# A change to a kernel

A Trainium2 kernel in raw Bass. Each change is traced through the code before it is run; then its result is given, and at the end why.

## The inputs

From the reference program:

~~~python
D_MODEL = 2048
BATCH = 1
SEQ = 256
DEPTH = 2
GRID_W = 64
N_MEM = 256
EPS = 1e-6
RW_HEADS = 16
RW_HEAD = 64
RW_WIDTH = RW_HEADS * RW_HEAD
W_LORA = 64
A_LORA = 64
V_LORA = 32
G_LORA = 160
RW_GN_EPS = 64e-5
AT_HEADS = 16
AT_KV_HEADS = 4
AT_HEAD = 64
AT_Q = AT_HEADS * AT_HEAD
AT_KV = AT_KV_HEADS * AT_HEAD
Q_BLOCK = 128
ROPE_THETA = 10000.0
X_HEADS = 4
X_HEAD = 128
X_WIDTH = X_HEADS * X_HEAD
D_FF = -(-8 * D_MODEL // (3 * 256)) * 256
RW_COLS = 3 * RW_WIDTH + 2 * W_LORA + 2 * A_LORA + G_LORA
AT_COLS = AT_Q + 2 * AT_KV
GATE_COLS = 2 * D_MODEL
IN_COLS = RW_COLS + AT_COLS + GATE_COLS
kernel_name = "bidir_rwkv7_axial_gqa_hybrid"
~~~

The reference program's inputs, by name, type and shape:

~~~text
x: float32 [1, 256, 2048]
mem: float32 [1, 256, 2048]
n_mix_pre: float32 [2, 2048]
n_mix_post: float32 [2, 2048]
n_x_pre: float32 [2, 2048]
n_x_post: float32 [2, 2048]
n_ffn_pre: float32 [2, 2048]
n_ffn_post: float32 [2, 2048]
n_mem: float32 [2, 2048]
w_in: float32 [2, 2048, 9120]
rw_mu_prev: float32 [2, 3488]
rw_mu_next: float32 [2, 3488]
rw_w0: float32 [2, 2, 1024]
rw_w_up: float32 [2, 2, 64, 1024]
rw_a0: float32 [2, 2, 1024]
rw_a_up: float32 [2, 2, 64, 1024]
rw_g_up: float32 [2, 160, 1024]
rw_v0: float32 [1, 1024]
rw_v_down: float32 [1, 1024, 32]
rw_v_up: float32 [1, 32, 1024]
rw_k_k: float32 [2, 1024]
rw_k_a: float32 [2, 1024]
rw_r_k: float32 [2, 16, 64]
rw_ln_w: float32 [2, 1024]
rw_ln_b: float32 [2, 1024]
w_rw_out: float32 [2, 1024, 2048]
at_q_norm: float32 [2, 64]
at_k_norm: float32 [2, 64]
w_at_out: float32 [2, 1024, 2048]
w_o: float32 [2, 2048, 2048]
x_wq: float32 [2, 2048, 512]
x_wkv: float32 [2, 2048, 1024]
x_wo: float32 [2, 512, 2048]
ffn_wg: float32 [2, 2048, 5632]
ffn_wu: float32 [2, 2048, 5632]
ffn_wd: float32 [2, 5632, 2048]
~~~

## The kernel

This version passes the check below. Parts that the changes do not touch are left out, as marked.

~~~python
from contextlib import ExitStack, contextmanager
import numpy as np
# ... lines 3 to 8 stand in the diff
P = 128
D_MODEL, SEQ, DEPTH, N_MEM = 2048, 256, 2, 256
GRID_W = 64
EPS = 1e-6
RW_HEADS, HEAD = 16, 64
RW_WIDTH = RW_HEADS * HEAD
W_LORA = A_LORA = 64
V_LORA, G_LORA = 32, 160
# ... lines 17 to 20 left out
X_HEADS, X_HEAD = 4, 128
X_WIDTH = X_HEADS * X_HEAD
D_FF = -(-8 * D_MODEL // (3 * 256)) * 256
LORA_COLS = 2 * W_LORA + 2 * A_LORA + G_LORA
RW_COLS = 3 * RW_WIDTH + LORA_COLS
AT_COLS = AT_Q + 2 * AT_KV
DECAY = float(np.exp(-0.5))
# ... lines 28 to 35 stand in the diff
CHUNK = 64
NCH = SEQ // CHUNK
FF_PARTS = (16, 16, 12)
LORA_W = (P, P, P, LORA_COLS - 3 * P)
# ... lines 40 to 88 left out
    tok = np.arange(SEQ)
# ... lines 90 to 95 left out
class Tally:
    def __init__(self, sem, scale=1):
        self.sem, self.count, self.loop, self.scale = sem, 0, None, scale
    def at(self, back=0):
        n = (self.count - back) * self.scale
        return n if self.loop is None else self.loop[0] * (self.loop[1] * self.scale) + n
    def next(self, n=1):
        self.count += n
        return self.at()
class Banks:
    def __init__(self, tally, drained):
        self.tally, self.drained = tally, drained
# ... lines 108 to 115 left out
def repeat(eng, times, per):
    start = {t: t.count for t in per}
    with eng.Fori(0, times) as i:
        for t, n in per.items():
            t.loop = (i, n)
        yield i
        for t, n in per.items():
            assert t.count - start[t] == n, (t.sem, t.count - start[t], n)
    for t, n in per.items():
        t.loop = None
        t.count = start[t] + times * n
def encoder_kernel(nc, a, out):
    with ExitStack() as ctx:
        def sb(name, shape):
# ... lines 130 to 146 stand in the diff
        cols = sb("cols", [P, DEPTH, N_COLS])
        cols_mix = sb("cols_mix", [P, DEPTH, 28])
        cols_ka = sb("cols_ka", [P, DEPTH, PAIRS])
        vdown = sb("vdown", [P, PAIRS, V_LORA])
        stat = sb("stat", [P, 64])
# ... lines 152 to 158 stand in the diff
            v = arena[:, off:off + n]
            if len(shape) == 1:
                return v
            return v.rearrange(f"p ({' '.join(names)}) -> p {' '.join(names)}", **dict(zip(names, shape)))
# ... lines 163 to 174 left out
        x_y = view(11776, X_HEADS, SEQ)
# ... lines 176 to 185 left out
        OFF = {32: view(13312, 2, NCH, P),
# ... lines 187 to 218 left out
        Uc = sb("Uc", [P, 2, HEAD])
        St = sb("St", [P, 2, HEAD])
# ... lines 221 to 227 stand in the diff
        work = psum[:, 4:8, :]
        gate_acc = psum[:, 6:8, :]
# ... lines 230 to 244 left out
        s_mem_free = sem("tok_buf_free_for_mem")
        s_gain = sem("gain_row_landed")
        s_gain_free = sem("gain_row_free")
        s_lw = sem("lora_weights_landed")
# ... lines 249 to 254 stand in the diff
        s_gate = sem("gate_unit_emptied")
        s_x_idle = sem("x_idle_from_vector")
        s_x_saved = sem("x_saved_in_dram")
        s_x_back = sem("x_back_in_place")
        s_rows_free = sem("unit_rows_transposed")
# ... lines 260 to 268 left out
        s_for_pe = sem("vector_result_for_tensor")
        s_for_act = sem("vector_result_for_scalar")
        s_from_act = sem("scalar_result_for_vector")
        s_out = sem("output_stored")
        w_in = a["w_in"]
# ... lines 274 to 280 stand in the diff
        def _(sp):
            slab = Tally(s_used)
            sp.dma_start(const[:, :], a["shape_constants"]).then_inc(s_const, 16)
            sp.dma_start(x, a["x"].rearrange("b (t p) d -> p (b t) d", p=P)).then_inc(s_x, 16)
            def load(src, note=False):
                slot = slab.count % RING
                if slab.count >= RING:
                    sp.wait_ge(s_used, slab.at(RING - 1))
                    if note:
                        sp.sem_inc(s_asked, 1)
                slab.next()
                for dst, part in src(ring[:, slot]):
# ... lines 293 to 353 stand in the diff
            sp.dma_start(out.rearrange("b (t p) d -> p (b t) d", p=P), x).then_inc(s_x, 16)
            sp.wait_ge(s_x, 32)
        @block.gpsimd
        def _(pool):
# ... lines 358 to 435 left out
                    pool.dma_start(gain_row, a[name][l].partition_broadcast(P)).then_inc(s_gain, 16)
# ... lines 437 to 442 stand in the diff
            gate = Tally(s_gate)
            gate.next()
            full = Tally(s_full)
            for_pe = Tally(s_for_pe)
            lw = Tally(s_lw, 16)
            scan = Banks(Tally(s_sfull), s_sdrained)
# ... lines 449 to 487 stand in the diff
            def fill(products, aligned=False):
                b = full.count % 4
                if full.count >= 4:
                    pe.wait_ge(s_drained, full.at(3))
                last = products(work[:, b, :])
                n = 1 + (-(full.count + 1) % 4 if aligned else 0)
                last.then_inc(s_full, n)
                full.next(n)
                return full.at()
            def have(n):
                pe.wait_ge(s_drained, n)
            def transpose_unit(ub, tiles, lag, aligned=False):
                pe.wait_ge(s_emptied, emptied.at(lag))
                for b0 in range(0, len(tiles), 2):
                    def go(bank):
                        for j, w in enumerate(tiles[b0:b0 + 2]):
                            for tok in range(TOK):
                                c0 = (b0 + j) * P
                                last = nc.tensor.transpose(bank[0:w, j * SEQ + tok * P:j * SEQ + (tok + 1) * P],
                                                           rows[:, ub, tok, c0:c0 + w], ident)
                        return last
                    fill(go, aligned and b0 + 2 >= len(tiles))
            def transpose_tok(n_src=TOK):
                for tok in range(TOK):
                    pe.wait_ge(s_for_pe, for_pe.next())
                    for g in range(KD // 4):
                        def go(bank):
                            for j in range(4):
# ... lines 516 to 524 stand in the diff
                pe.wait_ge(s_sdrained[b], free)
# ... lines 526 to 548 left out
            for l in range(DEPTH):
                for g in range(2):
                    n = GROUP_ROWS[g]
# ... lines 552 to 569 stand in the diff
                    fill(lambda bank: nc.tensor.matmul(bank, head_ones, sq_tmp, start=True, stop=True))
                    pe.wait_ge(s_for_pe, for_pe.next())
# ... lines 572 to 593 left out
                if l:
                    pe.wait_ge(s_for_pe, for_pe.next())
                    def low(bank):
                        for j in range(PAIRS):
                            last = nc.tensor.matmul(bank[0:V_LORA, 0:SEQ], vdown[:, j, :], v_all[:, j, :],
                                                    start=j == 0, stop=j == PAIRS - 1)
                        return last
# ... lines 601 to 607 stand in the diff
                        for _ in range(n):
                            next(beside, None)
                    pe.wait_ge(s_lw, lw.next(7 if l else 6))
# ... lines 611 to 737 left out
                    def y_turn(bank):
                        for c2 in range(NCH // 2):
                            two_chunks = Yc[:, 2 * c2:2 * c2 + 2, :].rearrange("p c n -> p (c n)")
                            last = nc.tensor.transpose(bank[:, c2 * P:(c2 + 1) * P], two_chunks, ident)
# ... lines 742 to 761 stand in the diff
                    def go(bank):
# ... lines 763 to 768 left out
                for b2 in range(2):
                    def go(bank):
                        for j in range(2):
                            for st in range(2):
                                b = 2 * b2 + j
# ... lines 774 to 802 stand in the diff
                    rows_free.next()
                act.wait_ge(s_used, slab.next(nslab))
                nc.scalar.activation(rows[:, ub, :, 0:width], acc[:, ub, :, 0:width], ACT.Copy).then_inc(s_emptied, 1)
# ... lines 806 to 845 left out
            scan = Banks(Tally(s_sfull), s_sdrained)
            act_bank = [0]
            act.sem_inc(s_gate, 1)
            for l in range(DEPTH):
                act.wait_ge(s_mem, 16 * (l + 1))
# ... lines 851 to 868 stand in the diff
                    exps(HEAD ** -0.5)
                act.wait_ge(s_for_act, for_act.next())
# ... lines 871 to 874 left out
                nc.scalar.activation(lora_in[0:32, 2, 1, :], low_in[0:32, 3, :], ACT.Sigmoid).then_inc(s_from_act, 1)
# ... lines 876 to 882 stand in the diff
                        nc.scalar.activation(tmp2[:, :], tmp2[:, :], ACT.Sigmoid)
                    nc.scalar.activation(sig, sig, ACT.Sigmoid).then_inc(s_from_act, 1)
# ... lines 885 to 923 left out
                    for n in range(NCH):
                        bank = sbank()
                        sdrain(nc.scalar.activation(Wc[:, :, :].rearrange("p d n -> p (d n)"), bank[:, 0:P], ACT.Copy))
                        skip(3 if n < NCH - 1 else 2)
                    root(stat[:, 8:12])
# ... lines 929 to 969 stand in the diff
            for_pe = Tally(s_for_pe)
            for_act = Tally(s_for_act)
            from_act = Tally(s_from_act)
            gain = Tally(s_gain, 16)
            scan = Banks(Tally(s_sfull), s_sdrained)
# ... lines 975 to 980 left out
            def own(ins):
                ins.then_inc(s_dve, 1)
                dve.wait_ge(s_dve, step.next())
# ... lines 984 to 989 left out
            def act_result():
                dve.wait_ge(s_from_act, from_act.next())
            def bank():
                b = full.count % 4
                dve.wait_ge(s_full, full.next())
                return work[:, b, :]
            def drain(ins, n=1, wait=False, aligned=False):
                if aligned:
                    pad = -full.count % 4
                    full.next(pad)
                    n += pad
                ins.then_inc(s_drained, n)
                drained.next(n)
                if wait:
                    dve.wait_ge(s_drained, drained.at())
# ... lines 1005 to 1014 left out
            def skipped():
                b, free = scan.now()
                scan.tally.next()
# ... lines 1018 to 1023 stand in the diff
                act_result()
                act_result()
# ... lines 1026 to 1032 left out
            def turned_rows(gains=None):
                for tok in range(TOK):
                    for g in range(KD // 4):
# ... lines 1036 to 1044 stand in the diff
                    dve.wait_ge(s_x_back, 16 * (l + 1))
# ... lines 1046 to 1049 left out
            def nudge_act():
                dve.sem_inc(s_for_act, 1)
                for_act.next()
# ... lines 1053 to 1076 left out
            for l in range(DEPTH):
                dve.sem_inc(s_mem_free, 1)
                dve.wait_ge(s_mem, 16 * (l + 1))
# ... lines 1080 to 1087 stand in the diff
                        V.tensor_copy(memk[:, 2 * b:2 * b + 1, :], src[:, 0:1, :]).then_inc(s_rows_free, 1)
                        drain(V.tensor_copy(memk[:, 2 * b + 1:2 * b + 2, :], src[:, 1:2, :]))
# ... lines 1090 to 1097 left out
                def shifted(src, t, w, mix, prev, nxt):
                    dst = t
# ... lines 1100 to 1107 stand in the diff
                                k = u * 4 + b * 2 + j
                                zt = streams[:, 0:5:2, k * SEQ:(k + 1) * SEQ]
# ... lines 1110 to 1112 left out
                                ins = shifted(src[:, j * SEQ:(j + 1) * SEQ], zt[:, i, :], P, mx[:, bass.ts(i, 1)], pv[:, bass.ts(i, 1)], nx[:, bass.ts(i, 1)])
                                if j:
# ... lines 1115 to 1120 stand in the diff
                        k = 24 + 2 * b + j
                        w = LORA_W[2 * b + j]
                        ins = shifted(src[0:w, j * SEQ:(j + 1) * SEQ], low_in[0:w, k - 24, :], w, cols_mix[0:w, l, k:k + 1],
                                      col(l, "rw_mu_prev", k)[0:w], col(l, "rw_mu_next", k)[0:w])
                        if j:
                            drain(ins, wait=True)
# ... lines 1127 to 1132 stand in the diff
                        if b or u == 2:
                            V.tensor_copy(dst[:, 0:1, :], src[:, 0:SEQ].rearrange("p (j n) -> p j n", j=1)).then_inc(s_rows_free, 1)
                            drain(V.tensor_copy(dst[:, 1:2, :], src[:, SEQ:2 * SEQ].rearrange("p (j n) -> p j n", j=1)), wait=True, aligned=u == 2)
# ... lines 1136 to 1141 stand in the diff
                    to_pe(V.tensor_tensor(flat(sq_tmp), qi, qi, ALU.mult))
                    src = bank()
                    ins = V.tensor_scalar(flat(rt_tmp), src, 1.0 / HEAD, EPS, ALU.mult, ALU.add)
# ... lines 1145 to 1181 left out
                with repeat(dve, PAIRS, {scan.tally: PER_PAIR, for_pe: 4, for_act: 5, from_act: 3, step: N_STEP[l]}) as i:
# ... lines 1183 to 1331 left out
                    while scan.tally.count - start < PER_PAIR:
                        b, read = scan.now()
# ... lines 1334 to 1350 stand in the diff
                dve.sem_inc(s_x_idle, 1)
                for tok in range(TOK):
# ... lines 1353 to 1362 stand in the diff
                        V.tensor_copy(x_q[:, 2:3, :], src[:, 0:1, :]).then_inc(s_rows_free, 1)
                        drain(V.tensor_copy(x_q[:, 3:4, :], src[:, 1:2, :]), aligned=True)
                    else:
                        drain(V.tensor_copy(x_q[:, 0:2, :], src))
# ... lines 1367 to 1373 stand in the diff
                turned_rows(colv(l, "n_ffn_pre", KD))
# ... lines 1375 to 1406 stand in the diff
    return l * UNITS + n
# ... lines 1408 to 1427 left out
~~~

## The check

Each version is built for the chip and then run in the instruction-level simulator with its race detector on. The run must end, and the outputs must be finite and agree with the reference within bounds. A version can fail by a data race, a semaphore race, a deadlock, NaN or inf, wrong values, a read of memory that it has not written, or a refusal by the build. The simulator fills memory that was never written with NaN and refuses most reads of bytes that still belong to an earlier tile. The race detector takes semaphore waits and drains, with what follows from them, as order. Queue order serves between TensorE's matmuls and transposes, except in the row-tile case below; on another engine it does not order a compute instruction's write after an earlier compute instruction's read, whatever the distance. It also counts as data races, when nothing orders them, two engines on one PSUM bank and 32-partition quadrant, reads included; two matmuls from different row tiles of one tiling mode into one bank and quadrant; and two Pool instructions in which different Q7 cores both read or both write the same 16 partitions, the cores being counted from each operand's start partition. A wait on an engine's compute instruction covers its earlier compute instructions. Most reads of SBUF or PSUM bytes last written under another tensor's name are refused, padding included.

## Change 1, to the kernel above

~~~diff
--- before.py
+++ after.py
@@ -3,6 +3,7 @@
 import concourse.bass as bass
 from concourse import mybir
 F32 = mybir.dt.float32
+F32R = mybir.dt.float32r
 ALU = mybir.AluOpType
 ACT = mybir.ActivationFunctionType
 AX_X = mybir.AxisListType.X
@@ -28,8 +29,8 @@
 TOK = SEQ // P
 KD = D_MODEL // P
 UNIT = 512
-SLAB_K = 2
-RING = 4
+RING = 8
+AHEAD = 6
 PAIRS = RW_HEADS // 2
 SCAN_BANKS = 6
 PER_PAIR = 54
@@ -130,17 +131,23 @@
             return ctx.enter_context(nc.sbuf_tensor("sb_" + name, shape, F32))
         def sem(name):
             return ctx.enter_context(nc.semaphore(name))
+        with ExitStack() as places:
+            ring_parts, opT_parts, arena_parts, streams_parts, y_at_parts = (
+                places.enter_context(nc.sbuf_tensor(f"sb_{name}_parts", shape, F32R))
+                for name, shape in (("ring", [P, RING, UNIT]), ("opT", [P, KD, SEQ]), ("arena", [P, 14336]),
+                                    ("streams", [P, 5, D_MODEL]), ("y_at", [P, PAIRS, SEQ])))
+        ring = sb("ring", [P, RING, UNIT])
+        opT = sb("opT", [P, KD, SEQ])
+        arena = sb("arena", [P, 14336])
         streams = sb("streams", [P, 5, D_MODEL])
+        y_at = sb("y_at", [P, PAIRS, SEQ])
         x = streams[:, 1:5:2, :]
         tok_buf = sb("tok_buf", [P, TOK, D_MODEL])
-        opT = sb("opT", [P, KD, SEQ])
-        ring = sb("ring", [P, RING, SLAB_K, UNIT])
         rows = sb("rows", [P, 2, TOK, UNIT])
         r_all, k_all, v_all = (streams[:, b, :].rearrange("p (i n) -> p i n", i=PAIRS) for b in (0, 2, 4))
         y_rw = r_all
         low_in = sb("low_in", [P, 4, SEQ])
         v_first = sb("v_first", [P, PAIRS, SEQ])
-        y_at = sb("y_at", [P, PAIRS, SEQ])
         memk = sb("memk", [P, X_HEADS, N_MEM])
         memv = sb("memv", [P, TOK, X_WIDTH])
         const = sb("const", [P, N_CONST])
@@ -152,7 +159,6 @@
         lora_w = sb("lora_w", [P, 4, P])
         lora_in = sb("lora_in", [P, 3, 2, SEQ])
         v_low = lora_in[32:32 + V_LORA, 2, 1, :]
-        arena = sb("arena", [P, 14336])
         def view(off, *shape):
             n = int(np.prod(shape))
             names = "abcd"[:len(shape)]
@@ -221,7 +227,24 @@
         prow = view(0, DEPTH, 2, P)
         junk = view(0, D_MODEL)
         gain_row = view(2048, D_MODEL)
-        hidT = view(4096, 16, SEQ)
+        tiles8 = lambda t: t.rearrange("p (k n) -> p k n", n=SEQ)
+        ring_high = arena_parts[:, 4096:8192].rearrange("p (s n) -> p s n", s=RING)
+        ring_high_f32 = arena[:, 4096:8192].rearrange("p (s n) -> p s n", s=RING)
+        op_high, op_high_f32 = tiles8(arena_parts[:, 8192:12288]), tiles8(arena[:, 8192:12288])
+        xy_low = tiles8(arena_parts[:, 11776:12800])
+        hid_high = [tiles8(streams_parts[:, 0, :]), tiles8(streams_parts[:, 2, :])]
+        hid_high_f32 = [tiles8(streams[:, 0, :]), tiles8(streams[:, 2, :])]
+        hid_low = [tiles8(streams_parts[:, 4, :]), y_at_parts[:, :, :]]
+        def operand(k):
+            return op_high[:, k, :], opT_parts[:, k, :]
+        def y_rw_operand(k):
+            return op_high[:, k, :], tiles8(streams_parts[:, 0, :])[:, k, :]
+        def y_at_operand(k):
+            return op_high[:, PAIRS + k, :], y_at_parts[:, k, :]
+        def x_y_operand(k):
+            return op_high[:, k, :], xy_low[:, k, :]
+        def hidden(k):
+            return hid_high[k // 8][:, k % 8, :], hid_low[k // 8][:, k % 8, :]
         psum = ctx.enter_context(nc.psum_tensor("psum", [P, 8, 512], F32))
         gates = streams[:, 1:5, :].rearrange("p (t b) d -> p t (b d)", t=TOK).rearrange("p t (u n) -> p u t n", n=UNIT)
         acc = psum[:, 0:4, :].rearrange("p (u t) n -> p u t n", t=TOK)
@@ -249,6 +272,9 @@
         s_lw_free = sem("lora_weights_free")
         s_land = [sem(f"slab_landed{i}") for i in range(RING)]
         s_used = sem("slab_used")
+        s_high = sem("slab_high_part_ready")
+        s_split = sem("slab_split")
+        s_operand = sem("operand_split")
         s_asked = sem("branch_weights_asked_for")
         s_emptied = sem("unit_emptied")
         s_branch = sem("branch_unit_emptied")
@@ -274,7 +300,7 @@
         C_LORA, C_Q = 3 * RW_WIDTH, RW_COLS
         C_KV, C_G = RW_COLS + AT_Q, RW_COLS + AT_COLS
         def slabs_of(w2d, ncols):
-            return w2d.rearrange("(s t p) (u n) -> u s p t n", t=SLAB_K, p=P, n=ncols)
+            return w2d.rearrange("(s p) (u n) -> u s p n", p=P, n=ncols)
         rows_landed = Tally(s_rows, 16)
         block = ctx.enter_context(nc.Block())
         @block.sync
@@ -293,61 +319,61 @@
                     sp.dma_start(dst, part).then_inc(s_land[slot], 32 // len(src(ring[:, slot])))
             def whole(part):
                 w = part.shape[-1]
-                return lambda r: [(r[:, :, 0:w], part)]
+                return lambda r: [(r[:, 0:w], part)]
             for l in range(DEPTH):
                 mem_w = slabs_of(a["x_wkv"][l], UNIT)
                 for u in range(2):
-                    for s in range(8):
+                    for s in range(16):
                         load(whole(mem_w[u, s]))
                 rkv = slabs_of(w_in[l][:, 0:3 * RW_WIDTH], UNIT)
-                with repeat(sp, 3, {slab: 16}) as i:
+                with repeat(sp, 3, {slab: 32}) as i:
                     for j in range(2):
-                        v = rkv.rearrange("(i j) s p t n -> j i s p t n", j=2)[j]
-                        for s in range(8):
+                        v = rkv.rearrange("(i j) s p n -> j i s p n", j=2)[j]
+                        for s in range(16):
                             load(whole(v[i, s]))
                 lora = slabs_of(w_in[l][:, C_LORA:C_LORA + LORA_COLS], LORA_COLS)
-                for s in range(8):
+                for s in range(16):
                     load(whole(lora[0, s]))
                 qkv = slabs_of(w_in[l][:, C_Q:C_Q + AT_COLS], UNIT)
                 for u in range(3):
-                    for s in range(8):
+                    for s in range(16):
                         load(whole(qkv[u, s]))
                 gate_w = slabs_of(w_in[l][:, C_G:C_G + 2 * D_MODEL], UNIT)
                 wr, wa = slabs_of(a["w_rw_out"][l], UNIT), slabs_of(a["w_at_out"][l], UNIT)
-                with repeat(sp, PAIRS, {slab: 8}) as i:
+                with repeat(sp, PAIRS, {slab: 16}) as i:
+                    for s in range(16):
+                        load(whole(gate_w[i, s]))
+                with repeat(sp, 4, {slab: 16}) as i:
                     for s in range(8):
-                        load(whole(gate_w[i, s]))
-                with repeat(sp, 4, {slab: 8}) as i:
-                    for s in range(4):
                         load(whole(wr[i, s]), note=s == 0)
-                    for s in range(4):
+                    for s in range(8):
                         load(whole(wa[i, s]))
                 wo = slabs_of(a["w_o"][l], UNIT)
-                with repeat(sp, 4, {slab: 8}) as i:
-                    for s in range(8):
+                with repeat(sp, 4, {slab: 16}) as i:
+                    for s in range(16):
                         load(whole(wo[i, s]))
                 xq = slabs_of(a["x_wq"][l], UNIT)
-                for s in range(8):
+                for s in range(16):
                     load(whole(xq[0, s]))
                 xo = slabs_of(a["x_wo"][l], UNIT)
                 for u in range(4):
-                    for s in range(2):
+                    for s in range(4):
                         load(whole(xo[u, s]))
                 wg, wu = slabs_of(a["ffn_wg"][l], 256), slabs_of(a["ffn_wu"][l], 256)
                 t0 = 0
                 for tiles in FF_PARTS:
                     n = tiles // 2
-                    g_v = wg[t0 // 2:t0 // 2 + n].rearrange("(i j) s p t n -> j i s p t n", j=2)
-                    u_v = wu[t0 // 2:t0 // 2 + n].rearrange("(i j) s p t n -> j i s p t n", j=2)
-                    with repeat(sp, n // 2, {slab: 16}) as i:
+                    g_v = wg[t0 // 2:t0 // 2 + n].rearrange("(i j) s p n -> j i s p n", j=2)
+                    u_v = wu[t0 // 2:t0 // 2 + n].rearrange("(i j) s p n -> j i s p n", j=2)
+                    with repeat(sp, n // 2, {slab: 32}) as i:
                         for j in range(2):
-                            for s in range(8):
-                                load(lambda r, j=j, s=s: [(r[:, :, 0:256], g_v[j][i, s]), (r[:, :, 256:512], u_v[j][i, s])])
+                            for s in range(16):
+                                load(lambda r, j=j, s=s: [(r[:, 0:256], g_v[j][i, s]), (r[:, 256:512], u_v[j][i, s])])
                     wd = slabs_of(a["ffn_wd"][l][t0 * P:(t0 + tiles) * P, :], UNIT)
-                    wd_v = wd.rearrange("(i j) s p t n -> j i s p t n", j=2)
-                    with repeat(sp, 2, {slab: tiles}) as i:
+                    wd_v = wd.rearrange("(i j) s p n -> j i s p n", j=2)
+                    with repeat(sp, 2, {slab: 2 * tiles}) as i:
                         for j in range(2):
-                            for s in range(tiles // 2):
+                            for s in range(tiles):
                                 load(whole(wd_v[j][i, s]))
                     t0 += tiles
             sp.wait_ge(s_out, 1)
@@ -437,6 +463,8 @@
         @block.tensor
         def _(pe):
             slab = Tally(s_used)
+            split = Tally(s_split)
+            ready = Tally(s_operand)
             emptied = Tally(s_emptied)
             branch = Tally(s_branch)
             branch.next(2)
@@ -449,39 +477,38 @@
             scan_before, scan_last, scan_start = None, [None], [0]
             from_act = Tally(s_act_pe)
             from_pool = Tally(s_pool)
-            def unit(ub, nslab, operand, k0=0, width=UNIT, wait=True, between=None):
+            def unit(ub, nslab, operand, width=UNIT, wait=True, between=None):
                 if wait:
                     if emptied.count >= 2:
                         pe.wait_ge(s_emptied, emptied.at(1))
                     emptied.next()
-                for s in range(nslab):
-                    slot, use = slab.count % RING, slab.count // RING + 1
-                    val = 32 * use if slab.loop is None else slab.loop[0] * (slab.loop[1] // RING * 32) + 32 * use
+                for k in range(nslab):
+                    slot = slab.count % RING
                     slab.next()
-                    pe.wait_ge(s_land[slot], val)
-                    for t in range(SLAB_K):
-                        for tok in range(TOK):
-                            k = SLAB_K * s + t
-                            last = nc.tensor.matmul(acc[:, ub, tok, 0:width], operand[:, k0 + k, tok * P:(tok + 1) * P],
-                                                    ring[:, slot, t, 0:width], start=k == 0, stop=k == SLAB_K * nslab - 1)
+                    pe.wait_ge(s_split, split.next())
+                    high, low = operand(k)
+                    w_high, w_low = ring_high[:, slot, 0:width], ring_parts[:, slot, 0:width]
+                    for tok in range(TOK):
+                        c = slice(tok * P, (tok + 1) * P)
+                        nc.tensor.matmul(acc[:, ub, tok, 0:width], high[:, c], w_high, start=k == 0, stop=False)
+                        nc.tensor.matmul(acc[:, ub, tok, 0:width], high[:, c], w_low, start=False, stop=False)
+                        last = nc.tensor.matmul(acc[:, ub, tok, 0:width], low[:, c], w_high, start=False, stop=k == nslab - 1)
                     last.then_inc(s_used, 1)
-                    if between and s == nslab // 2 - 1:
+                    if between and k == nslab // 2 - 1:
                         between()
             def gate_unit():
                 pe.wait_ge(s_gate, gate.at())
                 gate.next()
-                for s in range(8):
+                for k in range(KD):
                     slot, use = slab.count % RING, slab.count // RING + 1
                     pe.wait_ge(s_land[slot], slab.loop[0] * (slab.loop[1] // RING * 32) + 32 * use)
                     slab.next()
-                    for t in range(SLAB_K):
-                        for tok in range(TOK):
-                            k = SLAB_K * s + t
-                            last = nc.tensor.matmul(gate_acc[:, tok, :], opT[:, k, tok * P:(tok + 1) * P], ring[:, slot, t, :],
-                                                    start=k == 0, stop=k == KD - 1)
-                            if (t, tok) == (SLAB_K - 1, TOK - 1):
-                                last.then_inc(s_used, 1)
-                            yield
+                    for tok in range(TOK):
+                        last = nc.tensor.matmul(gate_acc[:, tok, :], opT[:, k, tok * P:(tok + 1) * P], ring[:, slot, :],
+                                                start=k == 0, stop=k == KD - 1)
+                        if tok == TOK - 1:
+                            last.then_inc(s_used, 1)
+                        yield
             def settle():
                 if emptied.count:
                     pe.wait_ge(s_emptied, emptied.at())
@@ -516,9 +543,9 @@
                                 k = 4 * g + j
                                 last = nc.tensor.transpose(bank[:, j * P:(j + 1) * P], tok_buf[:, tok, k * P:(k + 1) * P], ident)
                             return last
-                        n = fill(go)
-                have(n)
+                        fill(go)
                 settle()
+                pe.wait_ge(s_operand, ready.next())
             def sfill(products, pad=0):
                 nonlocal scan_before
                 b, free = scan.now()
@@ -552,18 +579,18 @@
                     fill(lambda bank: nc.tensor.transpose(bank[:, 0:n], prow[0:n, l, g, :], ident[0:n, 0:n]))
             for l in range(DEPTH):
                 transpose_tok()
-                unit(0, 8, opT)
-                unit(1, 8, opT)
+                unit(0, 16, operand)
+                unit(1, 16, operand)
                 transpose_unit(0, [P] * 4, 1)
                 transpose_tok()
-                with repeat(pe, 3, {slab: 16, emptied: 2, full: 4}):
-                    unit(0, 8, opT)
-                    unit(1, 8, opT, between=lambda: transpose_unit(0, [P] * 4, 1))
+                with repeat(pe, 3, {slab: 32, split: 32, emptied: 2, full: 4}):
+                    unit(0, 16, operand)
+                    unit(1, 16, operand, between=lambda: transpose_unit(0, [P] * 4, 1))
                     transpose_unit(1, [P] * 4, 0)
-                unit(0, 8, opT, width=LORA_COLS)
-                unit(1, 8, opT, between=lambda: transpose_unit(0, LORA_W, 1))
-                unit(0, 8, opT, between=lambda: transpose_unit(1, [P] * 4, 1))
-                unit(1, 8, opT, between=lambda: transpose_unit(0, [P] * 4, 1))
+                unit(0, 16, operand, width=LORA_COLS)
+                unit(1, 16, operand, between=lambda: transpose_unit(0, LORA_W, 1))
+                unit(0, 16, operand, between=lambda: transpose_unit(1, [P] * 4, 1))
+                unit(1, 16, operand, between=lambda: transpose_unit(0, [P] * 4, 1))
                 transpose_unit(1, [P] * 2, 0, aligned=True)
                 with repeat(pe, 5, {full: 4, for_pe: 2}):
                     pe.wait_ge(s_for_pe, for_pe.next())
@@ -601,7 +628,7 @@
                     fill(low, aligned=True)
                 pe.wait_ge(s_for_pe, for_pe.next())
                 settle()
-                with repeat(pe, PAIRS, {scan.tally: PER_PAIR, for_pe: 4, from_act: 1, from_pool: 1, slab: 8, gate: 1, lw: 7 if l else 6}):
+                with repeat(pe, PAIRS, {scan.tally: PER_PAIR, for_pe: 4, from_act: 1, from_pool: 1, slab: 16, gate: 1, lw: 7 if l else 6}):
                     scan_start[0] = scan.tally.count
                     beside = gate_unit()
                     def step(n=1):
@@ -742,20 +769,20 @@
                         return last
                     sfill(y_turn, pad=PER_PAIR)
                 pe.wait_ge(s_gate, gate.at())
-                pe.wait_ge(s_for_pe, for_pe.next())
-                with repeat(pe, 4, {slab: 8, branch: 2}):
+                pe.wait_ge(s_operand, ready.next())
+                with repeat(pe, 4, {slab: 16, split: 16, branch: 2}):
                     pe.wait_ge(s_branch, branch.at(1))
-                    unit(0, 4, y_rw, wait=False)
+                    unit(0, 8, y_rw_operand, wait=False)
                     pe.wait_ge(s_branch, branch.at())
-                    unit(1, 4, y_at, wait=False)
+                    unit(1, 8, y_at_operand, wait=False)
                     branch.next(2)
                 pe.wait_ge(s_branch, branch.at())
                 transpose_tok()
-                with repeat(pe, 2, {slab: 16, emptied: 2}):
-                    unit(0, 8, opT)
-                    unit(1, 8, opT)
+                with repeat(pe, 2, {slab: 32, split: 32, emptied: 2}):
+                    unit(0, 16, operand)
+                    unit(1, 16, operand)
                 transpose_tok()
-                unit(0, 8, opT)
+                unit(0, 16, operand)
                 transpose_unit(0, [P] * 4, 0, aligned=True)
                 have(full.at())
                 for b in range(X_HEADS):
@@ -774,29 +801,45 @@
                                 last = nc.tensor.matmul(bank[:, j * SEQ:(j + 1) * SEQ], memv[:, st, b * X_HEAD:(b + 1) * X_HEAD],
                                                         probT[:, b, st * SEQ:(st + 1) * SEQ], start=st == 0, stop=st == 1)
                         return last
-                    n = fill(go, aligned=b2 == 1)
-                have(n)
-                unit(1, 2, x_y)
+                    fill(go, aligned=b2 == 1)
+                pe.wait_ge(s_operand, ready.next())
+                unit(1, 4, x_y_operand)
                 for u in range(1, 4):
-                    unit((u + 1) % 2, 2, x_y)
+                    unit((u + 1) % 2, 4, x_y_operand)
                 transpose_tok()
                 ub = 1
                 for tiles in FF_PARTS:
                     settle()
-                    with repeat(pe, tiles // 4, {slab: 16, emptied: 2, full: 4}):
-                        unit(1, 8, opT)
-                        unit(0, 8, opT, between=lambda: transpose_unit(1, [P] * 2, 1))
-                        transpose_unit(0, [P] * 2, 0, aligned=True)
+                    for half in range(0, tiles, 8):
+                        with repeat(pe, min(8, tiles - half) // 4, {slab: 32, split: 32, emptied: 2, full: 4}):
+                            unit(1, 16, operand)
+                            unit(0, 16, operand, between=lambda: transpose_unit(1, [P] * 2, 1))
+                            transpose_unit(0, [P] * 2, 0, aligned=True)
                     have(full.at())
-                    with repeat(pe, 2, {slab: tiles, emptied: 2}):
-                        unit(1, tiles // 2, hidT)
-                        unit(0, tiles // 2, hidT)
+                    with repeat(pe, 2, {slab: 2 * tiles, split: 2 * tiles, emptied: 2}):
+                        unit(1, tiles, hidden)
+                        unit(0, tiles, hidden)
         @block.scalar
         def _(act):
             slab = Tally(s_used)
+            to_split = Tally(None)
             for_act = Tally(s_for_act)
             rows_free = Tally(s_rows_free)
-            def unit_rows(ub, nslab, width=UNIT, turned=True):
+            def high(n):
+                for _ in range(n):
+                    slot, use = to_split.count % RING, to_split.count // RING + 1
+                    loop = to_split.loop
+                    act.wait_ge(s_land[slot], 32 * use if loop is None else loop[0] * (loop[1] // RING * 32) + 32 * use)
+                    nc.scalar.activation(ring_high[:, slot, :], ring[:, slot, :], ACT.Copy).then_inc(s_high, 1)
+                    to_split.next()
+            def operand_high():
+                for tok in range(TOK):
+                    c = slice(tok * P, (tok + 1) * P)
+                    act.wait_ge(s_for_act, for_act.next())
+                    nc.scalar.activation(op_high[:, :, c], opT[:, :, c], ACT.Copy).then_inc(s_from_act, 1)
+                    from_act.next()
+            def unit_rows(ub, nslab, width=UNIT, turned=True, split=None):
+                high(nslab if split is None else split)
                 if rows_free.count >= 2:
                     act.wait_ge(s_rows_free, rows_free.at(1))
                 if turned:
@@ -851,18 +894,22 @@
                 if l == 0:
                     act.wait_ge(s_x, 16)
                 act.wait_ge(s_for_act, for_act.next())
+                if l == 0:
+                    high(AHEAD)
                 rms(tok_buf)
-                unit_rows(0, 8)
-                unit_rows(1, 8, turned=False)
+                operand_high()
+                unit_rows(0, 16)
+                unit_rows(1, 16, turned=False)
                 act.wait_ge(s_for_act, for_act.next())
                 rms(x)
-                with repeat(act, 3, {slab: 16, rows_free: 2}):
-                    unit_rows(0, 8)
-                    unit_rows(1, 8)
-                unit_rows(0, 8, LORA_COLS)
-                unit_rows(1, 8)
-                unit_rows(0, 8)
-                unit_rows(1, 8)
+                operand_high()
+                with repeat(act, 3, {slab: 32, to_split: 32, rows_free: 2}):
+                    unit_rows(0, 16)
+                    unit_rows(1, 16)
+                unit_rows(0, 16, LORA_COLS)
+                unit_rows(1, 16)
+                unit_rows(0, 16)
+                unit_rows(1, 16, split=16 - AHEAD)
                 with repeat(act, 5, {for_act: 1, from_act: 1}):
                     root(rt_tmp)
                 with repeat(act, AT_KV_HEADS, {for_act: 1, from_act: 1}):
@@ -876,7 +923,7 @@
                 from_act.next()
                 if l:
                     act.wait_ge(s_x_saved, 16 * l)
-                with repeat(act, PAIRS, {scan.tally: PER_PAIR, for_act: 5, from_act: 3, slab: 8}) as i:
+                with repeat(act, PAIRS, {scan.tally: PER_PAIR, for_act: 5, from_act: 3, slab: 16}) as i:
                     start = scan.tally.count
                     act.wait_ge(s_for_act, for_act.next())
                     if l:
@@ -929,41 +976,64 @@
                     bank = sbank()
                     turned_pairs(tmp[:, :].rearrange("p (c k n) -> p c k n", k=2, n=CHUNK), bank)
                     skip(PER_PAIR - (scan.tally.count - start))
-                    act.wait_ge(s_used, slab.next(8))
+                    act.wait_ge(s_used, slab.next(16))
                     act.wait_ge(s_for_act, for_act.next())
                     nc.scalar.activation(gates[:, i], gate_acc, ACT.Sigmoid).then_inc(s_gate, 1)
-                slab.next(4 * 8)
+                nc.scalar.activation(op_high[:, 0:PAIRS, :], y_rw, ACT.Copy)
+                nc.scalar.activation(op_high[:, PAIRS:2 * PAIRS, :], y_at[:, :, :], ACT.Copy).then_inc(s_from_act, 1)
+                from_act.next()
+                to_split.next(PAIRS * 16)
+                high(AHEAD)
+                with repeat(act, 4, {slab: 16, to_split: 16}):
+                    high(16)
+                    slab.next(16)
                 def product(n, nslab, ubs):
                     for j in range(n):
+                        high(nslab)
                         act.wait_ge(s_used, slab.next(nslab))
                         nc.scalar.activation(tok_buf[:, :, j * UNIT:(j + 1) * UNIT], acc[:, ubs[j]], ACT.Copy).then_inc(s_emptied, 1)
-                product(4, 8, (0, 1, 0, 1))
+                operand_high()
+                product(4, 16, (0, 1, 0, 1))
                 act.wait_ge(s_emptied, emptied_now(l, "wo"))
                 rms(tok_buf)
                 act.wait_ge(s_for_act, for_act.next())
                 rms(x)
-                unit_rows(0, 8)
+                operand_high()
+                unit_rows(0, 16, split=16 - AHEAD)
                 exps(X_HEAD ** -0.5)
-                product(4, 2, (1, 0, 1, 0))
+                act.wait_ge(s_for_act, for_act.next())
+                nc.scalar.activation(op_high[:, 0:X_HEADS, :], x_y, ACT.Copy).then_inc(s_from_act, 1)
+                from_act.next()
+                high(AHEAD)
+                product(4, 4, (1, 0, 1, 0))
                 act.wait_ge(s_emptied, emptied_now(l, "xo"))
                 rms(tok_buf)
                 act.wait_ge(s_for_act, for_act.next())
                 rms(x)
-                for tiles in FF_PARTS:
-                    with repeat(act, tiles // 4, {slab: 16, rows_free: 2, from_act: 2}):
-                        for ub in (1, 0):
-                            act.wait_ge(s_rows_free, rows_free.at(1))
-                            rows_free.next()
-                            act.wait_ge(s_used, slab.next(8))
-                            nc.scalar.activation(rows[:, ub, :, 0:256], acc[:, ub, :, 0:256], ACT.Silu).then_inc(s_from_act, 1)
-                            from_act.next()
-                    slab.next(2 * tiles)
+                operand_high()
+                for part, tiles in enumerate(FF_PARTS):
+                    for half in range(0, tiles, 8):
+                        with repeat(act, min(8, tiles - half) // 4, {slab: 32, to_split: 32, rows_free: 2, from_act: 2}):
+                            for ub in (1, 0):
+                                high(16)
+                                act.wait_ge(s_rows_free, rows_free.at(1))
+                                rows_free.next()
+                                act.wait_ge(s_used, slab.next(16))
+                                nc.scalar.activation(rows[:, ub, :, 0:256], acc[:, ub, :, 0:256], ACT.Silu).then_inc(s_from_act, 1)
+                                from_act.next()
+                    if l == DEPTH - 1 and part == len(FF_PARTS) - 1:
+                        high(4 * tiles - AHEAD)
+                    else:
+                        with repeat(act, 2, {to_split: 2 * tiles}):
+                            high(2 * tiles)
+                    slab.next(4 * tiles)
                 act.wait_ge(s_for_act, for_act.next())
                 rms(tok_buf)
         @block.vector
         def _(dve):
             V = nc.vector
             slab = Tally(s_used)
+            split = Tally(s_high)
             full = Tally(s_full)
             drained = Tally(s_drained)
             step = Tally(s_dve)
@@ -1018,6 +1088,11 @@
                 return b, free + 2
             def shave(q):
                 dve.wait_ge(s_sdrained[q[0]], q[1])
+            def low(n):
+                for _ in range(n):
+                    slot = split.count % RING
+                    dve.wait_ge(s_high, split.next())
+                    V.tensor_tensor(ring_parts[:, slot, :], ring[:, slot, :], ring_high_f32[:, slot, :], ALU.subtract).then_inc(s_split, 1)
             def bc(ap, n):
                 return ap.unsqueeze(2).to_broadcast([ap.shape[0], ap.shape[1], n])
             def rms_scale():
@@ -1036,9 +1111,16 @@
                         src = bank().rearrange("p (j n) -> p j n", j=4)
                         dst = opT[:, 4 * g:4 * g + 4, tok * P:(tok + 1) * P]
                         if gains is None:
-                            drain(V.tensor_copy(dst, src))
+                            ins = V.tensor_copy(dst, src)
                         else:
-                            drain(V.tensor_tensor(dst, src, bc(gains[:, 4 * g:4 * g + 4], P), ALU.mult))
+                            ins = V.tensor_tensor(dst, src, bc(gains[:, 4 * g:4 * g + 4], P), ALU.mult)
+                        drain(ins, wait=g == KD // 4 - 1)
+                    nudge_act()
+                for tok in range(TOK):
+                    c = slice(tok * P, (tok + 1) * P)
+                    act_result()
+                    ins = V.tensor_tensor(opT_parts[:, :, c], opT[:, :, c], op_high_f32[:, :, c], ALU.subtract)
+                ins.then_inc(s_operand, 1)
             def post_norm(name):
                 rms_scale()
                 if name == "n_mix_post":
@@ -1080,8 +1162,11 @@
                 if l == 0:
                     dve.wait_ge(s_x, 16)
                 nudge_act()
+                if l == 0:
+                    low(AHEAD)
                 norm_rows(tok_buf)
                 turned_rows(colv(l, "n_mem", KD))
+                low(32)
                 for b in range(2):
                     src = bank().rearrange("p (j n) -> p j n", j=2)
                     if b:
@@ -1100,8 +1185,9 @@
                     own(V.tensor_scalar(dst, src, mix, None, ALU.mult))
                     own(V.scalar_tensor_tensor(dst[:, 1:SEQ], src[:, 0:SEQ - 1], prev, dst[:, 1:SEQ], ALU.mult, ALU.add))
                     return V.scalar_tensor_tensor(dst[:, 0:SEQ - 1], src[:, 1:SEQ], nxt, dst[:, 0:SEQ - 1], ALU.mult, ALU.add)
-                with repeat(dve, 3, {full: 4, drained: 4, step: 16}) as i:
+                with repeat(dve, 3, {full: 4, drained: 4, step: 16, split: 32}) as i:
                     for u in range(2):
+                        low((22, 10)[u])
                         for b in range(2):
                             src = bank()
                             for j in range(2):
@@ -1115,6 +1201,7 @@
                                     drain(ins)
                                 elif b:
                                     ins.then_inc(s_rows_free, 1)
+                low(22)
                 for b in range(2):
                     src = bank()
                     for j in range(2):
@@ -1127,6 +1214,7 @@
                         elif b:
                             ins.then_inc(s_rows_free, 1)
                 for u in range(3):
+                    low((16, 16, 4)[u])
                     for b in range(2 if u < 2 else 1):
                         src = bank()
                         dst = qk[:, 2 * u + b]
@@ -1136,6 +1224,8 @@
                         else:
                             drain(V.tensor_copy(dst, src.rearrange("p (j n) -> p j n", j=2)), wait=True)
                 own(V.tensor_copy(v_at, rows[:, 1, :, AT_KV:2 * AT_KV]))
+                dve.wait_ge(s_used, slab_now(l, "z"))
+                own(V.tensor_tensor(opT[:, :, :], opT[:, :, :], op_high_f32, ALU.add))
                 with repeat(dve, 5, {full: 4, drained: 4, for_pe: 2, for_act: 1, from_act: 1, step: 3}) as i:
                     qi = qk[:, i].rearrange("p a b -> p (a b)")
                     flat = lambda t: t.rearrange("p a b -> p (a b)")
@@ -1334,17 +1424,21 @@
                         dve.wait_ge(s_sdrained[b], read)
                         dve.sem_inc(s_sdrained[b], 2)
                         scan.tally.next()
-                dve.sem_inc(s_for_pe, 1)
-                for_pe.next()
                 dve.sem_inc(s_gain_free, 1)
+                act_result()
+                V.tensor_tensor(tiles8(streams_parts[:, 0, :]), y_rw, op_high_f32[:, 0:PAIRS, :], ALU.subtract)
+                V.tensor_tensor(y_at_parts[:, :, :], y_at[:, :, :], op_high_f32[:, PAIRS:2 * PAIRS, :], ALU.subtract).then_inc(s_operand, 1)
+                low(AHEAD)
                 slab.count = slab_now(l, "gates")
-                with repeat(dve, 4, {slab: 8, branch: 2, step: 1}) as i:
+                with repeat(dve, 4, {slab: 16, split: 16, branch: 2, step: 1}) as i:
                     tb_i = tok_buf[:, :, :].rearrange("p t (i n) -> p i t n", i=4)[:, i]
                     gate_a, gate_b = gates[:, 0:4][:, i], gates[:, 4:8][:, i]
-                    dve.wait_ge(s_used, slab.next(4))
+                    low(8)
+                    dve.wait_ge(s_used, slab.next(8))
                     V.tensor_tensor(tb_i, acc[:, 0], gate_a, ALU.mult).then_inc(s_branch, 1)
                     branch.next()
-                    dve.wait_ge(s_used, slab.next(4))
+                    low(8)
+                    dve.wait_ge(s_used, slab.next(8))
                     V.tensor_tensor(gate_b, acc[:, 1], gate_b, ALU.mult).then_inc(s_branch, 1)
                     dve.wait_ge(s_branch, branch.next())
                     own(V.tensor_tensor(tb_i, tb_i, gate_b, ALU.add))
@@ -1353,10 +1447,13 @@
                     dve.sem_inc(s_for_pe, 1)
                     for_pe.next()
                 turned_rows()
+                with repeat(dve, 2, {split: 32}):
+                    low(32)
                 post_norm("n_mix_post")
                 nudge_act()
                 norm_rows(x)
                 turned_rows(colv(l, "n_x_pre", KD))
+                low(16 - AHEAD)
                 for b in range(2):
                     src = bank().rearrange("p (j n) -> p j n", j=2)
                     if b:
@@ -1367,7 +1464,11 @@
                 dve.sem_inc(s_gain_free, 1)
                 softmax(X_HEAD ** -0.5)
                 for b2 in range(2):
-                    drain(V.tensor_copy(x_y[:, 2 * b2:2 * b2 + 2, :], bank().rearrange("p (j n) -> p j n", j=2)), aligned=b2 == 1)
+                    drain(V.tensor_copy(x_y[:, 2 * b2:2 * b2 + 2, :], bank().rearrange("p (j n) -> p j n", j=2)), aligned=b2 == 1, wait=b2 == 1)
+                nudge_act()
+                act_result()
+                V.tensor_tensor(xy_low, x_y, op_high_f32[:, 0:X_HEADS, :], ALU.subtract).then_inc(s_operand, 1)
+                low(AHEAD + 16)
                 post_norm("n_x_post")
                 nudge_act()
                 norm_rows(x)
@@ -1375,32 +1476,45 @@
                 dve.sem_inc(s_gain_free, 1)
                 slab.count = slab_now(l, "ffn")
                 for part, tiles in enumerate(FF_PARTS):
-                    with repeat(dve, tiles // 4, {slab: 16, full: 4, drained: 4, from_act: 2, step: 0}) as i:
+                    for half in range(0, tiles, 8):
+                        b = half // 8
+                        quads = lambda t: t.rearrange("p (i j t) n -> p j i t n", j=2, t=2)
+                        with repeat(dve, min(8, tiles - half) // 4, {slab: 32, split: 32, full: 4, drained: 4, from_act: 2, step: 2}) as i:
+                            for j, ub in enumerate((1, 0)):
+                                low((16, 10)[j])
+                                act_result()
+                                slab.next(16)
+                                V.tensor_tensor(rows[:, ub, :, 0:256], acc[:, ub, :, 256:512], rows[:, ub, :, 0:256], ALU.mult).then_inc(s_emptied, 1)
+                                if j == 0:
+                                    low(6)
+                                src = bank().rearrange("p (t n) -> p t n", t=2)
+                                own(V.tensor_copy(quads(hid_high[b])[:, j][:, i], src))
+                                dve.sem_inc(s_rows_free, 1)
+                                drain(V.tensor_tensor(quads(hid_low[b])[:, j][:, i], src, quads(hid_high_f32[b])[:, j][:, i], ALU.subtract), aligned=j == 1)
+                    def down(i, ahead=0):
                         for j, ub in enumerate((1, 0)):
-                            act_result()
-                            slab.next(8)
-                            V.tensor_tensor(rows[:, ub, :, 0:256], acc[:, ub, :, 256:512], rows[:, ub, :, 0:256], ALU.mult).then_inc(s_emptied, 1)
-                            src = bank().rearrange("p (t n) -> p t n", t=2)
-                            dst = hidT.rearrange("p (i j t) n -> p j i t n", j=2, t=2)[:, j]
-                            V.tensor_copy(dst[:, i, 0:1, :], src[:, 0:1, :]).then_inc(s_rows_free, 1)
-                            drain(V.tensor_copy(dst[:, i, 1:2, :], src[:, 1:2, :]), aligned=j == 1)
-                    with repeat(dve, 2, {slab: tiles, step: 0}) as i:
-                        for j, ub in enumerate((1, 0)):
-                            dve.wait_ge(s_used, slab.next(tiles // 2))
+                            low(tiles - (ahead if j else 0))
+                            dve.wait_ge(s_used, slab.next(tiles))
                             c = tok_buf[:, :, :].rearrange("p t (i j n) -> p j i t n", i=2, j=2)[:, j][:, i]
                             if part == 0:
                                 V.tensor_copy(c, acc[:, ub]).then_inc(s_emptied, 1)
                             else:
                                 V.tensor_tensor(c, c, acc[:, ub], ALU.add).then_inc(s_emptied, 1)
+                    if l == DEPTH - 1 and part == len(FF_PARTS) - 1:
+                        down(0)
+                        down(1, AHEAD)
+                    else:
+                        with repeat(dve, 2, {slab: 2 * tiles, split: 2 * tiles, step: 0}) as i:
+                            down(i)
                 dve.wait_ge(s_emptied, emptied_now(l, "end"))
                 nudge_act()
                 post_norm("n_ffn_post")
             dve.sem_inc(s_out, 1)
 N_STEP = {0: 36, 1: 38}
 def slab_now(l, where):
-    before = {"gates": 16 + 48 + 8 + 24 + 64, "ffn": 16 + 48 + 8 + 24 + 96 + 32 + 8 + 8}[where]
+    before = {"z": 192, "gates": 192 + 128, "ffn": 192 + 128 + 64 + 64 + 16 + 16}[where]
     return l * SLABS + before
-SLABS = 16 + 48 + 8 + 24 + 96 + 32 + 8 + 8 + 8 * 22 + 2 * sum(FF_PARTS)
+SLABS = 192 + 128 + 64 + 64 + 16 + 16 + 16 * 22 + 4 * sum(FF_PARTS)
 UNITS = 2 + 10 + 4 + 1 + 4 + 22 + 4 * len(FF_PARTS)
 def emptied_now(l, where):
     n = {"memv": 2, "wo": 16, "xo": 21, "end": UNITS}[where]
~~~

### Trace

1. The diff, hunk by hunk.
 - `F32R`, `RING = 8`, `AHEAD = 6` are added and `SLAB_K` is dropped.
 - Five `..._parts` tensors are allocated in F32R under `places`. They are released, and five F32 tensors of the same shapes are allocated in the same order.
 - The aliases come next: `ring_high`, `op_high` and `xy_low` on `arena_parts`; `ring_high_f32` and `op_high_f32` on `arena`; `hid_high`/`hid_low` on streams blocks 0, 2, 4 and `y_at`.
 - Semaphores `s_high`, `s_split`, `s_operand` are added.
 - SP loads one K tile per slab.
 - PE `unit` issues three F32R products per token tile; `gate_unit` stays F32.
 - ACT gains `high` and `operand_high`; DVE gains `low`, operand subtracts, and an add that restores `opT`.
 - Slab constants are recounted.

2. Space. The old ring held 4·2·512 = 4096 words per partition and the new one holds 8·512 = 4096. The other four F32 tensors keep their sizes. The `_parts` tensors live only inside `with ExitStack() as places`, so their bytes are reused. Growth is nil, and no build refusal for space follows. The opening question is what this reuse means for reads across the two names; step 7 takes it up.

3. Ring release. SP waits `s_used` at `slab.at(RING - 1)`, which is count − 7. For slab 8 that is `s_used ≥ 1`, so slab 0 was consumed. PE increments `s_used` on the last of the six products of slab k. Slab 8's DMA therefore follows every PE read of `ring_parts` slot 0, and also of `ring_high` slot 0, which ACT rewrites only after the new `s_land[0] ≥ 64`. Each single load gives 32//1 = 32 and each double load 2·16 = 32, agreeing with `32 * use`. Closed by those waits.

4. Split counts. Before the gates the slabs are mem 32, rkv 96, lora 16 and qkv 48, so 192, which is `slab_now(l, "z")`.
 - ACT highs: 6 + 32 + 96 + 16 + 16 + 16 + 10 = 192.
 - DVE lows: 6 + 32 + 3·32 + 22 + 16 + 16 + 4 = 192.
 - After the gates both take 6 and then 64 for the branches, leaving 6 ahead into `w_o`. 64 more leave 6 ahead into `xq`, and 10 finish it. Then 6 + 16 leave 6 ahead into the FFN.
 - An FFN trip on DVE is 16 + 10 + 6 = 32. Only the last layer's last part stops 6 short.
 The gate slabs, 8·16 = 128, are skipped through `to_split.next(PAIRS * 16)`. 192 and 128 are multiples of 8, so slots stay aligned. The counts agree.

5. Could `low((22, 10)[u])` block? In the first rkv trip DVE goes from 38 to 60. Slab 59 needs ACT's second `high(16)`, which runs up to 70 after ACT empties unit 0. Unit 0 ends at slab 47, and its 48 splits exist by then. Slab 59's load needs `s_used ≥ 52`, which is four K steps into unit 1 and before its `between` at k = 7. PE then needs `s_emptied` for unit 0, already given. No cycle appears here.

6. `operand_high` and `turned_rows`. DVE drains the last group with `wait=True` and then calls `nudge_act()`; ACT waits `s_for_act`, copies `opT` to `op_high` and increments `s_from_act`; DVE waits it in `act_result()` and subtracts; PE waits `s_operand`. Within the second loop the two token halves are disjoint, and the increment on the second covers the first. Ordering closes. In the gate phase, the restoring add waits `s_used` ≥ 192 in layer 0, so PE has finished all reads of `opT_parts`.

7. Who wrote the bytes, and under which name? ACT's first split, in layer 0, is
 `nc.scalar.activation(ring_high[:, slot, :], ring[:, slot, :], ACT.Copy).then_inc(s_high, 1)`.
 `ring_high` is `arena_parts[:, 4096:8192]`, so words 4096–4607 for slot 0 are written under the name `sb_arena_parts`. DVE then waits `s_high ≥ 1` and runs
 `V.tensor_tensor(ring_parts[:, slot, :], ring[:, slot, :], ring_high_f32[:, slot, :], ALU.subtract)`.
 `ring_high_f32` is `arena[:, 4096:8192]`, the tensor named `sb_arena`.

8. Either these two tensors share bytes or they do not. If the second series of allocations lands where the released one lay, which the equal shapes and order aim at, the read through `sb_arena` meets bytes last written under `sb_arena_parts`. The check refuses that. If they do not coincide, words 4096–4607 of `sb_arena` have no printed writer before this read, and the first subtraction reads unwritten memory. Semaphores cannot cure this: `s_high` orders the access, it does not change the name. The same four-byte width does not help either, since the stated rule goes by the tensor's name. No instruction rewriting those words under `sb_arena` is printed between `high(AHEAD)` and `low(AHEAD)`.

9. Other crossings of the same kind. `op_high_f32` in `turned_rows` reads `arena` after `op_high` wrote `arena_parts`. The restoring add reads `opT` after `opT_parts` was written in place, and `gate_unit` reads that sum under its own name. `hid_high_f32` reads `streams`, but `hid_high` there is written under `streams_parts`. By contrast, PE's operands `ring_high` and `ring_parts` are read under the names that wrote them, and a new DMA to `ring` restores `sb_ring` before ACT reads it. So the fault is confined to the F32 read-backs, but the first of them is on the startup path.

10. Operand legality. ACT and DVE both write SBUF, and the matmul operands are SBUF, 128 columns stationary and up to 512 moving, into one PSUM bank; the Trainium skill's PSUM page allows 512 fp32 columns per bank. Both operands of each product are F32R. Nothing printed makes the build refuse these.

11. After the scan, ACT copies `y_rw` and `y_at` into `op_high` with only the last gate's `s_for_act` before it, where DVE formerly signalled PE. Who writes the last `y_rw` columns, and which scan views lie in arena words 8192–12287, is in lines left out. This is unsettled, and it is met much later than step 7.

12. Weighing. Counts, slot reuse and the handshakes hold where printed. The read in step 7 lies in layer 0's first `low(AHEAD)`, occurs on every schedule, and crosses tensor names. The forecast is a refused read of another tensor's bytes, ahead of any possible ordering fault around the scan's end.

Verdict before the run: it reads memory that it has not written, or goes out of bounds (chance of passing: 25 in 100).

### Result

The version read memory that it had not written, or went out of bounds.

~~~text
RuntimeError: Attempt to read data for sbuf tensor sb_arena (id: 13) accessed memory that's potentially conflicting with
  - sb_arena_parts (line 136, 
~~~

## Trying a fix

Step 7 found this: the cut message's reader sb_arena (id 13) is `ring_high_f32`, its writer sb_arena_parts (line 136) `ring_high`. Step 9's crossings also need the writer's name; `high` needs whole LORA slabs, since 416 loaded columns leave 96 as sb_ring_parts; step 11 needs a signal.

~~~diff
--- before.py
+++ after.py
@@ -230,9 +230,9 @@
         tiles8 = lambda t: t.rearrange("p (k n) -> p k n", n=SEQ)
         ring_high = arena_parts[:, 4096:8192].rearrange("p (s n) -> p s n", s=RING)
-        ring_high_f32 = arena[:, 4096:8192].rearrange("p (s n) -> p s n", s=RING)
-        op_high, op_high_f32 = tiles8(arena_parts[:, 8192:12288]), tiles8(arena[:, 8192:12288])
+        ring_high_f32 = arena_parts[:, 4096:8192].bitcast(F32).rearrange("p (s n) -> p s n", s=RING)
+        op_high, op_high_f32 = tiles8(arena_parts[:, 8192:12288]), tiles8(arena_parts[:, 8192:12288].bitcast(F32))
         xy_low = tiles8(arena_parts[:, 11776:12800])
         hid_high = [tiles8(streams_parts[:, 0, :]), tiles8(streams_parts[:, 2, :])]
-        hid_high_f32 = [tiles8(streams[:, 0, :]), tiles8(streams[:, 2, :])]
+        hid_high_f32 = [tiles8(streams_parts[:, 0, :].bitcast(F32)), tiles8(streams_parts[:, 2, :].bitcast(F32))]
         hid_low = [tiles8(streams_parts[:, 4, :]), y_at_parts[:, :, :]]
         def operand(k):
@@ -332,5 +332,5 @@
                         for s in range(16):
                             load(whole(v[i, s]))
-                lora = slabs_of(w_in[l][:, C_LORA:C_LORA + LORA_COLS], LORA_COLS)
+                lora = slabs_of(w_in[l][:, C_LORA:C_LORA + UNIT], UNIT)
                 for s in range(16):
                     load(whole(lora[0, s]))
@@ -980,4 +980,5 @@
                     act.wait_ge(s_for_act, for_act.next())
                     nc.scalar.activation(gates[:, i], gate_acc, ACT.Sigmoid).then_inc(s_gate, 1)
+                act.wait_ge(s_for_act, for_act.next())
                 nc.scalar.activation(op_high[:, 0:PAIRS, :], y_rw, ACT.Copy)
                 nc.scalar.activation(op_high[:, PAIRS:2 * PAIRS, :], y_at[:, :, :], ACT.Copy).then_inc(s_from_act, 1)
@@ -1226,5 +1227,5 @@
                 own(V.tensor_copy(v_at, rows[:, 1, :, AT_KV:2 * AT_KV]))
                 dve.wait_ge(s_used, slab_now(l, "z"))
-                own(V.tensor_tensor(opT[:, :, :], opT[:, :, :], op_high_f32, ALU.add))
+                own(V.tensor_tensor(opT[:, :, :], opT_parts[:, :, :].bitcast(F32), op_high_f32, ALU.add))
                 with repeat(dve, 5, {full: 4, drained: 4, for_pe: 2, for_act: 1, from_act: 1, step: 3}) as i:
                     qi = qk[:, i].rearrange("p a b -> p (a b)")
@@ -1426,4 +1427,5 @@
                         scan.tally.next()
                 dve.sem_inc(s_gain_free, 1)
+                nudge_act()
                 act_result()
                 V.tensor_tensor(tiles8(streams_parts[:, 0, :]), y_rw, op_high_f32[:, 0:PAIRS, :], ALU.subtract)
~~~

Each read-back now goes through the tensor that wrote the bytes, viewed as F32, so names agree. LORA slabs fill all 512 columns; PE still multiplies 416. One added DVE nudge pairs with one ACT wait per layer, so counts hold. Space is unchanged. The risks are whether the view accepts `bitcast`, and arena views in left-out lines that may overlap `op_high` or `ring_high`; these keep the forecast only moderately favourable. Chance of passing: 57 in 100.

The patched version passed the check.

The passing run shows that the patch as a whole satisfies the check; it was not run on a chip. The `bitcast` lines change only the name that a read goes by, so for the reported pair they quiet the check and leave the program's work as it was. "step 11 needs a signal" was a guess at left-out lines: step 11 calls the point unsettled. They add order that the reported fault does not need.

## Why change 1 failed

The rule comes from the check's statement: most reads of bytes last written under another tensor's name are refused, padding included. Before the change each of these regions had one F32 tensor and one name, so a plain semaphore order was enough. A `bitcast` of the writer's tensor changes the type of the view and keeps that name.

The same rule covers the columns that a narrower load leaves alone, as in the lora slabs. Those columns would not reach a product, since PE reads `width=LORA_COLS`. For the reported pair the bytes and the `s_high` order stay as they were, so what the check refuses is the name alone.

On a chip. Only the checker objects to this; by the code and the pages no harm to the result on a chip follows (not run).

The trace in hindsight. Steps 7 and 8 decided it, and the message settles step 8's either-or: the tensors share bytes.

Step 9 is false in "a new DMA to `ring` restores `sb_ring` before ACT reads it" and "confined to the F32 read-backs". A lora slab writes 2·64 + 2·64 + 160 = 416 columns while `high` reads 512. The other crossings in step 9, through `op_high_f32`, `opT` and `hid_high_f32`, are mended in the patched version.

Step 11 rested on left-out lines. The patched version adds a signal from DVE before those copies, so its pass does not show whether the order was missing without it.

To carry over. When one SBUF region gets two tensor names, check for each read that every byte it covers, including columns a narrower load leaves alone, was last written under the name it reads; a bitcast of the writer's tensor keeps the name.
